# A change to a kernel

A Trainium2 kernel in raw Bass for eight cores. Each change is traced through the code before it is run; then its result is given, and at the end why.

## The inputs

From the reference program:

~~~python
D_MODEL = 1024
BATCH = 2
SEQ = 8192
DEPTH = 2
N_MEM = 256
D_A = D_MODEL // 2
D_B = D_MODEL // 2
A_KERNEL = 31
B_KERNEL = 3
D_EVEN_IN = 2 * D_A + 3 * D_B
CHUNK = 128
C_GROUPS = 8
D_C = D_MODEL
C_GROUP_DIM = D_C // C_GROUPS
XA_HEADS = 4
XA_HEAD_DIM = D_MODEL // XA_HEADS
D_FF = ((8 * D_MODEL // 3 + 255) // 256) * 256
N_EVEN = (DEPTH + 1) // 2
N_ODD = DEPTH // 2
RMS_EPS = 1e-6
LN_EPS = 1e-5
kernel_name = 'hybrid_conv_sgu_memxattn_encoder'
def setup_inputs(seed: int = 0) -> dict:
    key = jax.random.key(seed)
    ks = iter(jax.random.split(key, 40))
    def nrm(shape, scale):
        return jax.random.normal(next(ks), shape, jnp.float32) * scale
    def gain(shape):
        return 1.0 + 0.1 * jax.random.normal(next(ks), shape, jnp.float32)
    D = D_MODEL
    return {
        'x': nrm((BATCH, SEQ, D), 1.0),
        'mem': nrm((BATCH, N_MEM, D), 1.0),
        'g_mix': gain((DEPTH, D)),
        'g_xattn': gain((DEPTH, D)),
        'g_mem': gain((DEPTH, D)),
        'g_ffn': gain((DEPTH, D)),
        'g_final': gain((D,)),
        'ev_w_in': nrm((N_EVEN, D, D_EVEN_IN), D ** -0.5),
        'ev_a_conv_w': nrm((N_EVEN, A_KERNEL, D_A), A_KERNEL ** -0.5),
        'ev_a_conv_b': nrm((N_EVEN, D_A), 0.02),
        'ev_a_ln_g': gain((N_EVEN, D_A)),
        'ev_a_ln_b': nrm((N_EVEN, D_A), 0.02),
        'ev_b_conv_w': nrm((N_EVEN, B_KERNEL, D_B), B_KERNEL ** -0.5),
        'ev_b_conv_b': nrm((N_EVEN, D_B), 0.02),
        'ev_w_out': nrm((N_EVEN, D_A + D_B, D), (D_A + D_B) ** -0.5),
        'od_w_in': nrm((N_ODD, D, 2 * D_C), D ** -0.5),
        'od_c_ln_g': gain((N_ODD, D_C)),
        'od_c_ln_b': nrm((N_ODD, D_C), 0.02),
        'od_w_s': nrm((N_ODD, C_GROUPS, CHUNK, CHUNK), CHUNK ** -0.5),
        'od_b_s': gain((N_ODD, C_GROUPS, CHUNK)),
        'od_w_out': nrm((N_ODD, D_C, D), D_C ** -0.5),
        'xa_w_q': nrm((DEPTH, D, D), D ** -0.5),
        'xa_w_k': nrm((DEPTH, D, D), D ** -0.5),
        'xa_w_v': nrm((DEPTH, D, D), D ** -0.5),
        'xa_w_o': nrm((DEPTH, D, D), D ** -0.5),
        'ffn_w_gate': nrm((DEPTH, D, D_FF), D ** -0.5),
        'ffn_w_up': nrm((DEPTH, D, D_FF), D ** -0.5),
        'ffn_w_down': nrm((DEPTH, D_FF, D), D_FF ** -0.5),
    }
~~~

## The kernel

This version passes the check below. Parts that the changes do not touch are left out, as marked.

~~~python
import numpy as np
import concourse.bass as bass
import concourse.mybir as mybir
from concourse.bass_utils import run_bass_kernel_spmd
F32 = mybir.dt.float32
BF16 = mybir.dt.bfloat16
AF = mybir.ActivationFunctionType
ALU = mybir.AluOpType
NCORES = 8
D = 1024
KC = 8
SEQ = 8192
TCORE = 2048
TH = 1024
NHALF = 2
TT = 512
NTT = TH // TT
HALO = 16
XROWS = TH + 2 * HALO
DFF = 2816
FC = DFF // 128
NMEM = 256
NS = 4
WSLOT = 4096
RMS_EPS = 1e-6
# ... lines 26 to 28 left out
V_GMIX, V_GXA, V_GMEM, V_GFFN, V_GFIN = 0, 16, 32, 48, 64
V_CAW, V_CAB, V_LAG, V_LAB, V_CBW, V_CBB, V_LCG, V_LCB, NV = 72, 196, 200, 204, 208, 220, 224, 232, 240
# ... lines 31 to 38 left out
class Ring:
    def __init__(self, items):
        self.items = items
        self.i = 0
    def next(self):
        it = self.items[self.i % len(self.items)]
        self.i += 1
        return it
class Prog:
# ... lines 48 to 51 left out
        self.final_dma = set()
    def add(self, eng, fn, reads=(), writes=(), dma=None):
        o = Op()
        o.eng, o.fn, o.dma, o.need_inc, o.idx, o.dma_val = eng, fn, dma, False, None, None
# ... lines 56 to 93 left out
    def emit(self, nc, block, esem, dsem):
        def make(name):
            ops = self.streams[name]
            def body(e):
                waited = {}
                for o in ops:
                    need = {}
                    for d in o.deps:
                        if d.dma is not None:
                            key, val, h = ("d", d.dma), d.dma_val, dsem[d.dma]
                        else:
                            key, val, h = ("e", d.eng, d.idx[0]), d.idx[1], esem[(d.eng, d.idx[0])]
                        if need.get(key, (0, None))[0] < val:
                            need[key] = (val, h)
                    for key, (val, h) in need.items():
                        if key[0] == "e":
                            later = [k for k in waited if k[0] == "e" and k[1] == key[1] and k[2] > key[2]]
                            if later:
                                continue
                        if waited.get(key, 0) < val:
                            e.wait_ge(h, val)
                            waited[key] = val
                    ins = o.fn(e)
                    if o.dma is not None:
                        ins.then_inc(dsem[o.dma], 16)
                    elif o.need_inc:
                        ins.then_inc(esem[(name, o.idx[0])], 1)
# ... lines 121 to 129 left out
class Buf:
    __slots__ = ("t", "slot", "dma")
    def __init__(self, t, slot, dma=None):
        self.t = t
        self.slot = slot
        self.dma = dma
class Builder:
    def __init__(self):
        self.nc = bass.Bass("TRN2", target_bir_lowering=False)
        self.P = Prog()
        self.off = SB_BASE
# ... lines 141 to 147 left out
        self.xb = {}
        self._declare_dram()
        self._alloc()
    def sb(self, name, shape, dtype):
        sz = 4 if dtype == F32 else 2
        n = 1
        for s in shape[1:]:
            n *= s
        off = (self.off + 31) // 32 * 32
        t = self.nc.alloc_sbuf_tensor_at(name, list(shape), dtype, offset=off)
        self.off = off + n * sz
        assert self.off <= SB_LIMIT, (name, self.off)
        return t
    def _declare_dram(self):
# ... lines 162 to 172 stand in the diff
        self.od_w_out = din("od_w_out", [D, D])
        self.xa_w = {n: din("xa_w_" + n, [2, D, D]) for n in "qkvo"}
# ... lines 175 to 186 stand in the diff
        self.hTh_s = [S(f"hTh{k}") for k in range(KC)]
        self.nTh = self.sb("nTh", [128, KC, 2 * HALO], BF16)
        self.nTh_s = [S(f"nTh{k}") for k in range(KC)]
        self.ident = self.sb("ident", [128, 128], F32)
        self.ident_s = S("ident")
        self.ones = self.sb("ones", [128, 128], BF16)
        self.ones_s = S("ones")
        self.vec = self.sb("vec", [128, NV], F32)
        self.vec_s = S("vec")
        self.diagA = self.sb("diagA", [128, 4, 31, 128], BF16)
        self.diagA_s = S("diagA")
        self.diagB = self.sb("diagB", [128, 4, 3, 128], BF16)
        self.diagB_s = S("diagB")
        self.w_sT = self.sb("w_sT", [128, 8, 128], BF16)
# ... lines 201 to 213 stand in the diff
        self.small_s = S("small")
        self.epsc = self.sb("epsc", [128, 2], F32)
        self.epsc_s = S("epsc")
        u0 = self.off
        self.y = self.sb("y", [128, KC, TH], BF16)
# ... lines 219 to 229 stand in the diff
        self.a_ext_s = [S(f"a_ext{j}") for j in range(4)]
        self.ac = self.sb("ac", [128, 4, TT], F32)
        self.ac_s = [S(f"ac{j}") for j in range(4)]
        self.acb = self.sb("acb", [128, 4, TT], BF16)
# ... lines 234 to 248 stand in the diff
        self.oT = self.sb("oT", [128, KC, TH], BF16)
        self.oT_s = [[S(f"oT{k}_{t}") for t in range(NTT)] for k in range(KC)]
        self.pT = Ring([Buf(self.sb(f"pT{i}", [128, 2, TT], BF16), S(f"pT{i}")) for i in range(2)])
        self.kT = self.sb("kT", [128, KC, NMEM], BF16)
        self.kT_s = [S(f"kT{m}") for m in range(KC)]
        self.vv = self.sb("vv", [128, 2, D], BF16)
        self.vv_s = [S(f"vv{m}") for m in range(2)]
        u_end = max(u_end, self.off)
# ... lines 257 to 267 stand in the diff
        self.ps = [nc.alloc_psum_tensor(f"ps{i}", [128, TT], F32) for i in range(8)]
        self.ps_s = [S(f"ps{i}") for i in range(8)]
    def bank(self):
        for _ in range(16):
            b = self.bank_i % 8
            self.bank_i += 1
            if b in self.reserved:
                continue
            sl = self.ps_s[b]
            if sl.w is not None and not sl.r:
                continue
            return b
        raise RuntimeError("no free PSUM bank")
    def push(self, key, fn, lag=2):
        self.dq.append((fn, key, self.tickc + lag))
    def tick(self, n=None):
        self.tickc += 1
        n = self.tick_n if n is None else n
        while n > 0 and self.dq and self.dq[0][2] <= self.tickc:
            self.dq.pop(0)[0]()
            n -= 1
    def want(self, key):
        while any(e[1] == key for e in self.dq):
            self.dq.pop(0)[0]()
# ... lines 292 to 300 left out
    def norm_job(self, key, src_k, src_s, n, gcol, dst_k, dst_s):
        P = self.P
        st = {"b": None, "cnt": 0, "r": None}
        def sq(k):
            if st["b"] is None:
                st["b"] = self.bank()
                self.reserved.add(st["b"])
            b = st["b"]
            ps = self.ps[b]
            first, last = st["cnt"] == 0, st["cnt"] == KC - 1
            st["cnt"] += 1
            q = self.sqr.next()
            P.add("act", lambda e: e.activation(out=q.t[:, 0:n], in_=src_k(k), func=AF.Square),
                  reads=[src_s[k]], writes=[q.slot])
            P.add("pe", lambda e: e.matmul(ps[:, 0:n], lhsT=self.ones[:, :], rhs=q.t[:, 0:n], start=first, stop=last),
                  reads=[q.slot, self.ones_s], writes=[self.ps_s[b]])
        def rstd():
            assert st["cnt"] == KC
            st["r"] = self.rstd_bc(st["b"], n, 1.0 / D, RMS_EPS)
            self.reserved.discard(st["b"])
        def scale(k):
            r = st["r"]
            P.add("dve", lambda e: e.scalar_tensor_tensor(out=dst_k(k), in0=src_k(k),
                                                          scalar=self.vec[:, gcol + k:gcol + k + 1],
                                                          in1=r.t[:, 0:n], op0=ALU.mult, op1=ALU.mult),
                  reads=[src_s[k], r.slot, self.vec_s], writes=[dst_s[k]])
# ... lines 327 to 345 stand in the diff
        ps = self.ps[b]
        np_ = len(pairs)
        def fn(e):
            ins = None
            for i, (l, r) in enumerate(pairs):
                ins = e.matmul(ps[:, 0:n], lhsT=l, rhs=r, start=(i == 0), stop=(i == np_ - 1))
            return ins
        o = self.P.add("pe", fn, reads=reads, writes=[self.ps_s[b]])
        self.tick()
        return o
    def ld(self, w2d, c0, cw, kc, after=()):
# ... lines 357 to 360 left out
        src = w2d[:, c0:c0 + cw].rearrange("(k p) c -> p k c", p=128)
        self.P.add("pool", lambda e: e.dma_start(out=view, in_=src), reads=list(after), writes=[self.wbuf_s[i]],
                   dma=f"w{i}")
        return view, self.wbuf_s[i]
    def rstd_bc(self, b, n, scale, eps, extra_sub=None):
        ps = self.ps[b]
# ... lines 367 to 385 left out
    def rsqrt_small(self, src, dst, tmp, scale, eps):
        ec = 0 if eps == RMS_EPS else 1
        self.P.add("act", lambda e: e.activation(out=tmp, in_=src, func=AF.Ln, scale=scale,
                                                 bias=self.epsc[:, ec:ec + 1]),
                   reads=[self.small_s, self.epsc_s], writes=[self.small_s])
        self.P.add("act", lambda e: e.activation(out=dst, in_=tmp, func=AF.Exp, scale=-0.5),
                   reads=[self.small_s], writes=[self.small_s])
    def linear(self, slab, slab_s, mloc, kc, rhs_k, rhs_s, n):
        b = self.bank()
        pairs = [(slab[:, k, mloc * 128:(mloc + 1) * 128], rhs_k(k)) for k in range(kc)]
# ... lines 396 to 409 stand in the diff
                m = s_ * (cw // 128) + ml
# ... lines 411 to 420 stand in the diff
            sl1 = self.ld(w2d, 512, 512, kc)
            block(sl0[0], sl0[1], 0, 512, 0)
            block(sl1[0], sl1[1], 1, 512, 0)
            block(sl0[0], sl0[1], 0, 512, 1)
            block(sl1[0], sl1[1], 1, 512, 1)
        else:
            for s_ in range(D // 128):
# ... lines 428 to 436 stand in the diff
        P.add("sp", lambda e: e.dma_start(out=self.vec[:, :], in_=self.vecs), writes=[self.vec_s], dma="vec")
        P.add("pool", lambda e: e.memset(self.ident[:, :], 0.0), writes=[self.ident_s])
        P.add("pool", lambda e: e.affine_select(out=self.ident[:, :], in_=self.ident[:, :], pattern=[[-1, 128]],
                                                compare_op=ALU.not_equal, fill=1.0, base=0, channel_multiplier=1),
              reads=[self.ident_s], writes=[self.ident_s])
        P.add("pool", lambda e: e.memset(self.ones[:, :], 1.0), writes=[self.ones_s])
        P.add("pool", lambda e: e.memset(self.epsc[:, 0:1], RMS_EPS), writes=[self.epsc_s])
# ... lines 444 to 474 stand in the diff
                                       start=True, stop=True),
              reads=[self.w_sT_s, self.ones_s], writes=[self.ps_s[b2]])
        for gl in range(4):
            g = half * 4 + gl
            P.add("dve", lambda e, g=g, gl=gl: e.scalar_tensor_tensor(
                out=self.sgb[:, g, :], in0=ps2[:, gl * 128:(gl + 1) * 128],
                scalar=self.vec[:, V_LCB + g:V_LCB + g + 1], in1=self.sgb[:, g, :], op0=ALU.mult, op1=ALU.add),
                reads=[self.ps_s[b2], self.vec_s, self.sgb_s], writes=[self.sgb_s])
    def setup_diag(self, js, with_b, after=()):
        P = self.P
        for j in js:
            for k0 in range(0, 31, 4):
                nk = min(4, 31 - k0)
                c0 = V_CAW + j * 31 + k0
                P.add("pool", lambda e, j=j, k0=k0, nk=nk, c0=c0: e.tensor_tensor(
# ... lines 490 to 492 left out
                    op=ALU.mult), reads=[self.ident_s, self.vec_s] + list(after), writes=[self.diagA_s])
        if with_b:
            for j in range(4):
                P.add("pool", lambda e, j=j: e.tensor_tensor(
                    out=self.diagB[:, j, :, :],
# ... lines 498 to 660 stand in the diff
        tiles = [(tt, TT) for tt in range(NTT)] + [(-1, 2 * HALO)]
        def rhs_of(tt):
            if tt >= 0:
                self.want(("n", tt))
                sl = slice(tt * TT, (tt + 1) * TT)
# ... lines 666 to 681 left out
        for tt, n in tiles:
# ... lines 683 to 703 left out
        for tt in range(NTT):
# ... lines 705 to 707 left out
            for j in range(4):
                b = self.bank()
                pairs = [(self.diagA[:, j, k, :], self.a_ext[:, j, tt * TT + k + 1:tt * TT + k + 1 + TT])
# ... lines 711 to 733 left out
            msq = self.t32.next()
            P.add("dve", lambda e, mean=mean, msq=msq: e.tensor_tensor(out=msq.t[:, :], in0=mean.t[:, :],
                                                                      in1=mean.t[:, :], op=ALU.mult),
                  reads=[mean.slot], writes=[msq.slot])
# ... lines 738 to 744 stand in the diff
                      reads=[self.ac_s[j], mean.slot], writes=[self.ac_s[j]])
                P.add("dve", lambda e, j=j, rstd=rstd: e.tensor_tensor(out=self.ac[:, j, :], in0=self.ac[:, j, :],
                                                                      in1=rstd.t[:, :], op=ALU.mult),
                      reads=[self.ac_s[j], rstd.slot], writes=[self.ac_s[j]])
                P.add("act", lambda e, j=j, sl=sl: e.activation(
                    out=self.y[:, j, sl], in_=self.ac[:, j, :], func=AF.Silu,
                    scale=self.vec[:, V_LAG + j:V_LAG + j + 1], bias=self.vec[:, V_LAB + j:V_LAB + j + 1]),
# ... lines 752 to 755 left out
        for tt, n in tiles:
            for j in range(4):
# ... lines 758 to 764 left out
                if tt >= 0:
                    c0 = 1 + tt * TT
# ... lines 767 to 775 left out
        for tt in range(NTT):
# ... lines 777 to 791 left out
        self.proj_residual(self.ev_w_out, self.y, self.y_s, KC, nxt=V_GXA)
    def l1_mixer(self):
        P = self.P
# ... lines 795 to 798 left out
        sm = self.small
        mv = sm[:, 0:8].rearrange("p (c two) -> p c two", two=2)
        for tt in range(NTT):
            self.want(("n", tt))
            for cc in range(4):
                c = tt * 4 + cc
                for fh in range(2):
                    b = self.bank()
                    slab, ss = sv[fh]
                    pairs = [(self.nT[:, k, c * 128:(c + 1) * 128], slab[:, k, :]) for k in range(KC)]
# ... lines 809 to 812 left out
                st = self.t32.next()
# ... lines 814 to 823 left out
            P.add("act", lambda e: e.activation(out=sm[:, 12:16], in_=sm[:, 8:12], func=AF.Exp, scale=-0.5),
                  reads=[self.small_s], writes=[self.small_s])
            for cc in range(4):
                c = tt * 4 + cc
                P.add("dve", lambda e, cc=cc, c=c: e.tensor_scalar(
# ... lines 829 to 834 stand in the diff
                slab, ss = su[g // 4]
                bs = self.bank()
                ps = self.ps[bs]
                def fn(e, ps=ps, tt=tt, g=g):
                    ins = None
                    for cc in range(4):
                        c = tt * 4 + cc
                        ins = e.matmul(ps[:, cc * 128:(cc + 1) * 128], lhsT=self.v_ln[:, c, g * 128:(g + 1) * 128],
                                       rhs=self.w_sT[:, g, :], start=True, stop=True)
                    return ins
# ... lines 845 to 862 left out
        self.proj_residual(self.od_w_out, self.y, self.y_s, KC, nxt=V_GXA + 8)
    def xattn(self, l):
        P = self.P
        sm = self.small
        wk, wv = self.xa_w["k"][l], self.xa_w["v"][l]
        for s in range(2):
# ... lines 869 to 875 stand in the diff
        for s in range(2):
            slab, ss = self.ld(wv, s * 512, 512, KC)
# ... lines 878 to 884 stand in the diff
        wq = self.xa_w["q"][l]
        for s in range(2):
            slab, ss = self.ld(wq, s * 512, 512, KC)
            for tt in range(NTT):
                self.want(("n", tt))
                sl = slice(tt * TT, (tt + 1) * TT)
# ... lines 891 to 900 left out
        def stage_a(i):
            hh, tt = its[i]
            sl = slice(tt * TT, (tt + 1) * TT)
            pT = pTs[i] = self.pT.next()
            for mc in range(2):
                b = self.bank()
                pairs = [(self.kT[:, 2 * hh + hc, mc * 128:(mc + 1) * 128], self.qT[:, 2 * hh + hc, sl])
# ... lines 908 to 913 left out
        def stage_b(i):
# ... lines 915 to 926 left out
            for oc in range(2):
                b = self.bank()
                f0 = (2 * hh + oc) * 128
                pairs = [(self.vv[:, mc, f0:f0 + 128], pT.t[:, mc, :]) for mc in range(2)]
# ... lines 931 to 940 left out
    def ffn(self, l):
        P = self.P
        wg, wu, wd = self.ffn_w_gate[l], self.ffn_w_up[l], self.ffn_w_down[l]
        for s in range(6):
# ... lines 945 to 947 left out
            for tt in range(NTT):
                self.want(("n", tt))
                sl = slice(tt * TT, (tt + 1) * TT)
                for fl in range(cw // 128):
# ... lines 952 to 956 left out
                    t = self.t32.next()
                    P.add("act", lambda e, t=t, bg=bg: e.activation(out=t.t[:, :], in_=self.ps[bg][:, :], func=AF.Silu),
                          reads=[self.ps_s[bg]], writes=[t.slot])
                    P.add("dve", lambda e, t=t, bu=bu, f=f, sl=sl: e.tensor_tensor(
# ... lines 961 to 968 stand in the diff
        for s in old_slots:
            if s.w is not None:
                ws.append(s.w)
            for k, r in s.r.items():
                rs[(k, id(r))] = r
        for n in new_slots:
            for i, w in enumerate(ws):
                n.r[("fw", i)] = w
            for k, r in rs.items():
                n.r[("fr",) + k] = r
    def flat(self, *groups):
        out = []
        for g in groups:
            if isinstance(g, Slot):
                out.append(g)
            else:
                for x in g:
                    out.extend(self.flat(x))
# ... lines 987 to 1020 stand in the diff
                elif name.startswith("xa"):
# ... lines 1022 to 1037 stand in the diff
        from contextlib import ExitStack
        with ExitStack() as st:
            neps = self.P.assign()
            esem = {(e, i): st.enter_context(nc.semaphore(f"s_{e}{i}")) for e in Prog.ENGS for i in range(neps[e])}
            dsem = {n: st.enter_context(nc.semaphore("d_" + n)) for n in dma_names}
# ... lines 1043 to 1053 left out
def _host_inputs(inp):
    f = lambda a: np.ascontiguousarray(np.asarray(a, np.float32))
    x = f(inp["x"])
    mem = f(inp["mem"])
    vec = np.zeros((128, NV), np.float32)
# ... lines 1059 to 1070 left out
    vec[:, V_LAG:V_LAG + 4] = _fm(inp["ev_a_ln_g"][0])
    vec[:, V_LAB:V_LAB + 4] = _fm(inp["ev_a_ln_b"][0])
    vec[:, V_CBB:V_CBB + 4] = _fm(inp["ev_b_conv_b"][0])
    vec[:, V_LCG:V_LCG + 8] = _fm(inp["od_c_ln_g"][0])
# ... lines 1075 to 1081 stand in the diff
        "ffn_w_gate": f(inp["ffn_w_gate"]), "ffn_w_up": f(inp["ffn_w_up"]), "ffn_w_down": f(inp["ffn_w_down"]),
    }
# ... lines 1084 to 1100 stand in the diff
    nc = _get_program()
    in_maps = _host_inputs(inputs)
    res = run_bass_kernel_spmd(nc, in_maps, core_ids=list(range(NCORES)))
# ... lines 1104 to 1108 stand in the diff
~~~

## The check

Each version is built for the chip and then run in the instruction-level simulator with its race detector on. The run must end, and the outputs must be finite and agree with the reference within bounds. A version can fail by a data race, a semaphore race, a deadlock, NaN or inf, wrong values, a read of memory that it has not written, or a refusal by the build. The simulator fills memory that was never written with NaN and refuses most reads of bytes that still belong to an earlier tile. The race detector takes semaphore waits and drains, with what follows from them, as order. Queue order serves between TensorE's matmuls and transposes, except in the row-tile case below; on another engine it does not order a compute instruction's write after an earlier compute instruction's read, whatever the distance. It also counts as data races, when nothing orders them, two engines on one PSUM bank and 32-partition quadrant, reads included; two matmuls from different row tiles of one tiling mode into one bank and quadrant; and two Pool instructions in which different Q7 cores both read or both write the same 16 partitions, the cores being counted from each operand's start partition. A wait on an engine's compute instruction covers its earlier compute instructions. Most reads of SBUF or PSUM bytes last written under another tensor's name are refused, padding included.

## Change 1, to the kernel above

~~~diff
--- before.py
+++ after.py
@@ -162,11 +162,11 @@
         nc = self.nc
         def din(name, shape):
             return nc.dram_tensor(name, list(shape), F32, kind="ExternalInput").ap()
-        self.x_in = din("x_in", [NHALF, XROWS, D])
-        self.mem = din("mem", [NMEM, D])
+        self.x_in = din("x_in", [NHALF, D, XROWS])
+        self.mem = din("mem", [D, NMEM])
         self.vecs = din("vecs", [128, NV])
         self.lnc = din("lnc", [3, D])
-        self.od_w_s = din("od_w_s", [8, 128, 128])
+        self.od_w_s = din("od_w_s", [128, 8, 128])
         self.ev_w_in = din("ev_w_in", [D, 2560])
         self.ev_w_out = din("ev_w_out", [D, D])
         self.od_w_in = din("od_w_in", [D, 2048])
@@ -175,12 +175,12 @@
         self.ffn_w_gate = din("ffn_w_gate", [2, D, DFF])
         self.ffn_w_up = din("ffn_w_up", [2, D, DFF])
         self.ffn_w_down = din("ffn_w_down", [2, DFF, D])
-        self.out = nc.dram_tensor("out", [TCORE, D], F32, kind="ExternalOutput").ap()
+        self.out = nc.dram_tensor("out", [D, TCORE], F32, kind="ExternalOutput").ap()
     def _alloc(self):
         nc = self.nc
         S = Slot
-        self.hT = self.sb("hT", [128, KC, TH], F32)
-        self.hT_s = [[S(f"hT{k}_{t}") for t in range(NTT)] for k in range(KC)]
+        self.hb = [self.sb(f"hT{i}", [128, KC, TT], F32) for i in range(3)]
+        self.hb_s = [[S(f"hT{i}_{k}") for k in range(KC)] for i in range(3)]
         self.nT = self.sb("nT", [128, KC, TH], BF16)
         self.nT_s = [[S(f"nT{k}_{t}") for t in range(NTT)] for k in range(KC)]
         self.hTh = self.sb("hTh", [128, KC, 2 * HALO], F32)
@@ -201,13 +201,11 @@
         self.w_sT_s = S("w_sT")
         self.wbuf = [self.sb(f"wbuf{i}", [128, WSLOT], BF16) for i in range(NS)]
         self.wbuf_s = [S(f"wbuf{i}") for i in range(NS)]
-        self.xs = Ring([Buf(self.sb(f"xs{i}", [128, D], F32), S(f"xs{i}"), f"xs{i}") for i in range(3)])
         self.sqr = Ring([Buf(self.sb(f"sq{i}", [128, TT], BF16), S(f"sq{i}")) for i in range(4)])
         self.rsr = Ring([Buf(self.sb(f"rs{i}", [128, TT], F32), S(f"rs{i}")) for i in range(2)])
         self.t32 = Ring([Buf(self.sb(f"t32_{i}", [128, TT], F32), S(f"t32_{i}")) for i in range(4)])
         self.memnT = self.sb("memnT", [128, 2, KC, NMEM], BF16)
-        self.memnT_s = S("memnT")
-        self.junk_s = S("junk")
+        self.memnT_s = [S("memnT0"), S("memnT1")]
         self.sgb = self.sb("sgb", [128, 8, 128], F32)
         self.sgb_s = S("sgb")
         self.small = self.sb("small", [128, 16], F32)
@@ -219,11 +217,8 @@
         self.y_s = [[S(f"y{k}_{t}") for t in range(NTT)] for k in range(KC)]
         u1 = self.off
         self.off = u0
-        self.mst = self.sb("mst", [128, 2, D], F32)
-        self.mst_s = [S(f"mst{i}") for i in range(2)]
-        self.wst = self.sb("wst", [128, 2, 512], F32)
-        self.wst_s = [S(f"wst{i}") for i in range(2)]
-        self.junk = self.sb("junk", [128, D], BF16)
+        self.mst = self.sb("mst", [128, KC, NMEM], F32)
+        self.mst_s = S("mst")
         assert self.off <= u1
         self.off = u1
         self.a_ext = self.sb("a_ext", [128, 4, XROWS], BF16)
@@ -234,15 +229,14 @@
         self.acb_s = [S(f"acb{j}") for j in range(4)]
         self.sqa = self.sb("sqa", [128, 4, TT], BF16)
         self.sqa_s = [S(f"sqa{j}") for j in range(4)]
-        self.xh = self.sb("xh", [2 * HALO, D], F32)
-        self.xh_s = S("xh")
         u_end = self.off
         self.off = u1
         self.v_ln = self.sb("v_ln", [128, 8, D], BF16)
         self.v_ln_s = [S(f"v_ln{c}") for c in range(8)]
+        u_end = max(u_end, self.off)
+        self.off = u0
         self.vg4 = self.sb("vg4", [128, 4, D], F32)
         self.vg4_s = [S(f"vg4_{c}") for c in range(4)]
-        u_end = max(u_end, self.off)
         self.off = u0
         self.qT = self.sb("qT", [128, KC, TH], BF16)
         self.qT_s = [[S(f"qT{k}_{t}") for t in range(NTT)] for k in range(KC)]
@@ -257,11 +251,6 @@
         self.off = u0
         self.hid = self.sb("hid", [128, FC, TH], BF16)
         self.hid_s = [[S(f"hid{f}_{t}") for t in range(NTT)] for f in range(FC)]
-        u_end = max(u_end, self.off)
-        self.off = u0
-        self.nf = [self.sb(f"nf{t}", [128, KC, TT], F32) for t in range(NTT)]
-        self.nf_s = [[S(f"nf{t}_{k}") for k in range(KC)] for t in range(NTT)]
-        self.os = Ring([Buf(self.sb(f"os{i}", [128, D], F32), S(f"os{i}"), f"os{i}") for i in range(4)])
         u_end = max(u_end, self.off)
         self.off = u_end
         self.union_slot = S("union")
@@ -327,19 +316,40 @@
         class J:
             pass
         j = J()
-        j.key, j.sq, j.rstd, j.scale = key, sq, rstd, scale
+        j.key, j.sq, j.rstd, j.scale, j.st = key, sq, rstd, scale, st
+        def scale_with(other, k):
+            st["r"] = other.st["r"]
+            scale(k)
+        j.scale_with = scale_with
         return j
     def push_finish(self, j, lag):
         self.push(j.key, j.rstd, lag)
         for k in range(0, KC, 2):
             self.push(j.key, lambda k=k: (j.scale(k), j.scale(k + 1)), lag)
-    def main_job(self, tt, gcol, final=False):
+    def main_job(self, h, tt, gcol):
+        hb, hs = self.htile(h, tt)
         sl = slice(tt * TT, (tt + 1) * TT)
-        if final:
-            return self.norm_job(("n", tt), lambda k: self.hT[:, k, sl], [self.hT_s[k][tt] for k in range(KC)], TT,
-                                 gcol, lambda k: self.nf[tt][:, k, :], self.nf_s[tt])
-        return self.norm_job(("n", tt), lambda k: self.hT[:, k, sl], [self.hT_s[k][tt] for k in range(KC)], TT,
+        return self.norm_job(("n", tt), lambda k: hb[:, k, :], hs, TT,
                              gcol, lambda k: self.nT[:, k, sl], [self.nT_s[k][tt] for k in range(KC)])
+    def final_job(self, h, tt):
+        hb, hs = self.htile(h, tt)
+        return self.norm_job(("f", tt), lambda k: hb[:, k, :], hs, TT, V_GFIN, lambda k: hb[:, k, :], hs)
+    def htile(self, h, tt):
+        i = (2 * h + tt) % 3
+        return self.hb[i], self.hb_s[i]
+    def push_final(self, j, h, tt):
+        self.push(j.key, j.rstd, 1)
+        hb, hs = self.htile(h, tt)
+        c0 = h * TH + tt * TT
+        def piece(k):
+            j.scale(k)
+            j.scale(k + 1)
+            self.P.add("sp", lambda e: e.dma_start(
+                out=self.out[k * 128:(k + 2) * 128, c0:c0 + TT].rearrange("(k p) c -> p k c", p=128),
+                in_=hb[:, k:k + 2, :]), reads=[hs[k], hs[k + 1]], dma=f"os{k // 2}_{h}{tt}")
+            self.P.final_dma.add(f"os{k // 2}_{h}{tt}")
+        for k in range(0, KC, 2):
+            self.push(j.key, lambda k=k: piece(k), 1)
     def union_switch(self, new_slots):
         pass
     def mm_group(self, b, pairs, n, reads):
@@ -396,14 +406,14 @@
         self.mm_group(b, pairs, n, reads=[slab_s] + list(rhs_s))
         return b
     def residual_add(self, b, m, tt):
-        sl = slice(tt * TT, (tt + 1) * TT)
+        hb, hs = self.htile(self.h, tt)
         ps = self.ps[b]
-        self.P.add("dve", lambda e: e.tensor_tensor(out=self.hT[:, m, sl], in0=self.hT[:, m, sl], in1=ps[:, :],
-                                                    op=ALU.add),
-                   reads=[self.ps_s[b], self.hT_s[m][tt]], writes=[self.hT_s[m][tt]])
+        self.P.add("dve", lambda e: e.tensor_tensor(out=hb[:, m, :], in0=hb[:, m, :], in1=ps[:, :], op=ALU.add),
+                   reads=[self.ps_s[b], hs[m]], writes=[hs[m]])
     def proj_residual(self, w2d, src, src_s, kc, nxt=None, final=False):
         lag = 2 if kc == KC else 1
-        jobs = [self.main_job(tt, nxt, final) for tt in range(NTT)] if nxt is not None else None
+        h = self.h
+        jobs = [self.final_job(h, tt) if final else self.main_job(h, tt, nxt) for tt in range(NTT)]
         def block(slab, ss, s_, cw, tt):
             sl = slice(tt * TT, (tt + 1) * TT)
             for ml in range(cw // 128):
@@ -411,10 +421,12 @@
                 b = self.linear(slab, ss, ml, kc, lambda k, sl=sl: src[:, k, sl],
                                 [src_s[k][tt] for k in range(kc)], TT)
                 self.residual_add(b, m, tt)
-                if jobs is not None:
-                    j = jobs[tt]
-                    self.push(j.key, lambda j=j, m=m: j.sq(m), lag)
-                    if m == KC - 1 and not final:
+                j = jobs[tt]
+                self.push(j.key, lambda j=j, m=m: j.sq(m), lag)
+                if m == KC - 1:
+                    if final:
+                        self.push_final(j, h, tt)
+                    else:
                         self.push_finish(j, lag)
         if kc == KC:
             sl0 = self.ld(w2d, 0, 512, kc)
@@ -428,9 +440,8 @@
                 slab, ss = self.ld(w2d, s_ * 128, 128, kc)
                 for tt in range(NTT):
                     block(slab, ss, s_, 128, tt)
-                    if jobs is not None and not final and s_ == KC - 1 and tt == 0:
+                    if not final and s_ == KC - 1 and tt == 0:
                         self.want(jobs[0].key)
-        return jobs
     def setup(self):
         P = self.P
         nc = self.nc
@@ -444,31 +455,16 @@
         P.add("pool", lambda e: e.memset(self.epsc[:, 1:2], LN_EPS), reads=[self.epsc_s], writes=[self.epsc_s])
     def setup_dma(self):
         P = self.P
-        for mc in range(2):
-            P.add("sp", lambda e, mc=mc: e.dma_start(out=self.mst[:, mc, :], in_=self.mem[mc * 128:(mc + 1) * 128, :]),
-                  writes=[self.mst_s[mc]], dma=f"mst{mc}")
-        for half in range(2):
-            P.add("sp", lambda e, half=half: e.dma_start(
-                out=self.wst[:, half, :].rearrange("p (g q) -> p g q", q=128),
-                in_=self.od_w_s[half * 4:(half + 1) * 4].rearrange("g p q -> p g q")),
-                writes=[self.wst_s[half]], dma=f"wst{half}")
+        P.add("sp", lambda e: e.dma_start(out=self.mst[:, :, :], in_=self.mem.rearrange("(k p) m -> p k m", p=128)),
+              writes=[self.mst_s], dma="mst")
         P.add("sp", lambda e: e.dma_start(out=self.sgb[:, :, :].rearrange("p g q -> p (g q)"),
                                           in_=self.lnc[2, :].partition_broadcast(128)),
               writes=[self.sgb_s], dma="sgb")
     def setup_ws(self, half):
         P = self.P
-        b = self.bank()
-        ps = self.ps[b]
-        def fn(e):
-            ins = None
-            for i in range(4):
-                ins = e.transpose(ps[:, i * 128:(i + 1) * 128], self.wst[:, half, i * 128:(i + 1) * 128],
-                                  self.ident[:, :])
-            return ins
-        P.add("pe", fn, reads=[self.wst_s[half], self.ident_s], writes=[self.ps_s[b]])
-        P.add("act", lambda e: e.activation(
-            out=self.w_sT[:, half * 4:(half + 1) * 4, :], in_=ps[:, :].rearrange("p (g q) -> p g q", q=128),
-            func=AF.Copy), reads=[self.ps_s[b]], writes=[self.w_sT_s])
+        if half == 0:
+            P.add("pool", lambda e: e.dma_start(out=self.w_sT[:, :, :], in_=self.od_w_s), writes=[self.w_sT_s],
+                  dma="w_s")
         b2 = self.bank()
         ps2 = self.ps[b2]
         P.add("pe", lambda e: e.matmul(ps2[:, :], lhsT=self.ones[:, :], rhs=self.w_sT[:, half * 4:(half + 1) * 4, :],
@@ -498,163 +494,38 @@
                     in0=self.ident[:, :].unsqueeze(1).to_broadcast([128, 3, 128]),
                     in1=self.vec[:, V_CBW + j * 3:V_CBW + (j + 1) * 3].unsqueeze(2).to_broadcast([128, 3, 128]),
                     op=ALU.mult), reads=[self.ident_s, self.vec_s], writes=[self.diagB_s])
-    def setup_mem(self, mc):
-        P = self.P
-        sm = self.small
-        x = self.mst[:, mc, :]
-        xs_ = self.mst_s[mc]
-        c0 = 4 + mc * 4
-        P.add("act", lambda e: e.activation(out=self.junk[:, :], in_=x, func=AF.Square, accum_out=sm[:, c0:c0 + 1]),
-              reads=[xs_], writes=[self.junk_s, self.small_s])
-        self.rsqrt_small(sm[:, c0:c0 + 1], sm[:, c0 + 2:c0 + 3], sm[:, c0 + 1:c0 + 2], 1.0 / D, RMS_EPS)
-        P.add("dve", lambda e: e.tensor_scalar(out=x, in0=x, scalar1=sm[:, c0 + 2:c0 + 3], scalar2=None, op0=ALU.mult),
-              reads=[xs_, self.small_s], writes=[xs_])
-        for hf in range(2):
-            b = self.bank()
-            ps = self.ps[b]
-            def fn(e, ps=ps, hf=hf):
-                ins = None
-                for i in range(4):
-                    dc = hf * 4 + i
-                    ins = e.transpose(ps[:, i * 128:(i + 1) * 128], self.mst[:, mc, dc * 128:(dc + 1) * 128],
-                                      self.ident[:, :])
-                return ins
-            P.add("pe", fn, reads=[xs_, self.ident_s], writes=[self.ps_s[b]])
-            for l in range(2):
-                gc = V_GMEM + l * 8 + hf * 4
-                P.add("dve", lambda e, ps=ps, l=l, hf=hf, gc=gc: e.tensor_tensor(
-                    out=self.memnT[:, l, hf * 4:(hf + 1) * 4, mc * 128:(mc + 1) * 128],
-                    in0=ps[:, :].rearrange("p (a b) -> p a b", b=128),
-                    in1=self.vec[:, gc:gc + 4].unsqueeze(2).to_broadcast([128, 4, 128]), op=ALU.mult),
-                    reads=[self.ps_s[b], self.vec_s], writes=[self.memnT_s])
-    def x_dma(self, h, tb):
-        x = self.xs.next()
-        self.xb[(h, tb)] = x
-        self.P.add("sp", lambda e: e.dma_start(out=x.t[:, :], in_=self.x_in[h, tb * 128:(tb + 1) * 128, :]),
-                   writes=[x.slot], dma=x.dma)
-    def load_prefetch(self, h):
-        for tb in range(3):
-            self.x_dma(h, tb)
-    def load_x(self, h, st=None, fence=None, norm1=None):
-        P = self.P
-        def tile(tb):
-            x = self.xb.pop((h, tb))
-            tt = tb // 4
-            for hf in range(2):
-                b = self.bank()
-                ps = self.ps[b]
-                def fn(e, ps=ps, hf=hf):
-                    ins = None
-                    for i in range(4):
-                        dc = hf * 4 + i
-                        ins = e.transpose(ps[:, i * 128:(i + 1) * 128], x.t[:, dc * 128:(dc + 1) * 128],
-                                          self.ident[:, :])
-                    return ins
-                P.add("pe", fn, reads=[x.slot, self.ident_s], writes=[self.ps_s[b]])
-                dst = self.hT[:, hf * 4:(hf + 1) * 4, tb * 128:(tb + 1) * 128]
-                src = ps[:, :].rearrange("p (a b) -> p a b", b=128)
-                wr = [self.hT_s[hf * 4 + i][tt] for i in range(4)]
-                if (tb + hf) % 2 == 0 and not (st is not None and tb >= 4):
-                    P.add("act", lambda e, dst=dst, src=src: e.activation(out=dst, in_=src, func=AF.Copy),
-                          reads=[self.ps_s[b]], writes=wr)
-                else:
-                    P.add("dve", lambda e, dst=dst, src=src: e.tensor_copy(out=dst, in_=src),
-                          reads=[self.ps_s[b]], writes=wr)
-            if tb + 3 < TH // 128:
-                self.x_dma(h, tb + 3)
-        def halo_dma():
-            P.add("sp", lambda e: e.dma_start(out=self.xh[:, :], in_=self.x_in[h, TH:XROWS, :]),
-                  writes=[self.xh_s], dma="xh")
-        def halo():
-            b = self.bank()
-            ps = self.ps[b]
-            def fn(e):
-                ins = None
-                for dc in range(KC):
-                    ins = e.transpose(ps[:, dc * 32:(dc + 1) * 32], self.xh[:, dc * 128:(dc + 1) * 128],
-                                      self.ident[0:32, 0:32])
-                return ins
-            P.add("pe", fn, reads=[self.xh_s, self.ident_s], writes=[self.ps_s[b]])
-            P.add("dve", lambda e: e.tensor_copy(out=self.hTh[:, :, :],
-                                                 in_=ps[:, 0:256].rearrange("p (a b) -> p a b", b=32)),
-                  reads=[self.ps_s[b]], writes=self.hTh_s)
-        if st is None:
-            self.load_prefetch(h)
-            halo_dma()
-        for tb in range(4):
-            tile(tb)
-            self.tick()
-        j0 = self.main_job(0, V_GMIX)
-        j1 = self.main_job(1, V_GMIX)
+    def setup_mem(self):
+        ms = [self.mst_s] * KC
+        jobs = [self.norm_job("setup", lambda k: self.mst[:, k, :], ms, NMEM, V_GMEM + l * 8,
+                              lambda k, l=l: self.memnT[:, l, k, :], [self.memnT_s[l]] * KC) for l in range(2)]
+        j0, j1 = jobs
+        for k in range(KC):
+            self.push("setup", lambda k=k: j0.sq(k), 6)
+        self.push("setup", j0.rstd, 6)
+        for k in range(KC):
+            self.push("setup", lambda k=k: (j0.scale(k), j1.scale_with(j0, k)), 6)
+    def x_dma(self, h, tt):
+        hb, hs = self.htile(h, tt)
+        for k in range(0, KC, 2):
+            self.P.add("sp", lambda e, k=k: e.dma_start(
+                out=hb[:, k:k + 2, :],
+                in_=self.x_in[h, k * 128:(k + 2) * 128, tt * TT:(tt + 1) * TT].rearrange("(k p) c -> p k c", p=128)),
+                writes=[hs[k], hs[k + 1]], dma=f"x{k // 2}_{h}{tt}")
+    def halo_dma(self, h):
+        self.P.add("sp", lambda e: e.dma_start(
+            out=self.hTh[:, :, :], in_=self.x_in[h, :, TH:XROWS].rearrange("(k p) c -> p k c", p=128)),
+            writes=self.hTh_s, dma="xh")
+    def load_x(self, h, tt):
+        j = self.main_job(h, tt, V_GMIX)
+        for k in range(KC):
+            self.push(j.key, lambda k=k: j.sq(k), 1)
+        self.push_finish(j, 1)
+    def load_halo(self):
         jh = self.norm_job("halo", lambda k: self.hTh[:, k, :], self.hTh_s, 2 * HALO, V_GMIX,
                            lambda k: self.nTh[:, k, :], self.nTh_s)
-        k0, k1 = j0.key, j1.key
-        if st is not None:
-            for k in range(KC):
-                self.push(k0, lambda k=k: j0.sq(k), 0)
-            self.push(k0, norm1, 0)
-            self.push(k0, j0.rstd, 0)
-            self.push(k0, lambda: (j0.scale(0), j0.scale(1), j0.scale(2), j0.scale(3)), 0)
-            self.push(k0, lambda: (j0.scale(4), j0.scale(5), j0.scale(6), j0.scale(7)), 0)
-            for f in st:
-                self.push(k0, f, 0)
-            self.push(k0, fence, 0)
-            self.push(k0, halo_dma, 0)
-            for tb in range(4, 8):
-                self.push(k1, lambda tb=tb: tile(tb), 0)
-        else:
-            for k in range(4):
-                self.push(k0, lambda k=k: j0.sq(k), 0)
-            self.push(k1, lambda: tile(4), 0)
-            for k in range(4, 8):
-                self.push(k0, lambda k=k: j0.sq(k), 0)
-            self.push(k1, lambda: tile(5), 0)
-            self.push(k0, j0.rstd, 0)
-            self.push(k0, lambda: (j0.scale(0), j0.scale(1), j0.scale(2), j0.scale(3)), 0)
-            self.push(k1, lambda: tile(6), 0)
-            self.push(k0, lambda: (j0.scale(4), j0.scale(5), j0.scale(6), j0.scale(7)), 0)
-            self.push(k1, lambda: tile(7), 0)
-        for k in range(KC):
-            self.push(k1, lambda k=k: j1.sq(k), 1)
-        self.push_finish(j1, 1)
-        self.push("halo", halo, 0)
         for k in range(KC):
             self.push("halo", lambda k=k: jh.sq(k), 1)
         self.push_finish(jh, 1)
-    def store_norm(self, j, drain=True):
-        if drain:
-            self.want(j.key)
-        j.rstd()
-        for k in range(KC):
-            j.scale(k)
-    def store_pieces(self, h, act_tiles=()):
-        P = self.P
-        def piece(tt, tb):
-            x = self.os.next()
-            for hf in range(2):
-                b = self.bank()
-                ps = self.ps[b]
-                def fn(e, ps=ps, hf=hf):
-                    ins = None
-                    for i in range(4):
-                        dc = hf * 4 + i
-                        ins = e.transpose(ps[:, i * 128:(i + 1) * 128], self.nf[tt][:, dc, tb * 128:(tb + 1) * 128],
-                                          self.ident[:, :])
-                    return ins
-                rd = [self.nf_s[tt][hf * 4 + i] for i in range(4)]
-                P.add("pe", fn, reads=rd + [self.ident_s], writes=[self.ps_s[b]])
-                dst = x.t[:, hf * 512:(hf + 1) * 512]
-                if hf == 0 or tt in act_tiles:
-                    P.add("act", lambda e, dst=dst, ps=ps: e.activation(out=dst, in_=ps[:, :], func=AF.Copy),
-                          reads=[self.ps_s[b]], writes=[x.slot])
-                else:
-                    P.add("dve", lambda e, dst=dst, ps=ps: e.tensor_copy(out=dst, in_=ps[:, :]),
-                          reads=[self.ps_s[b]], writes=[x.slot])
-            r0 = h * TH + tt * TT + tb * 128
-            P.add("sp", lambda e: e.dma_start(out=self.out[r0:r0 + 128, :], in_=x.t[:, :]),
-                  reads=[x.slot], dma=x.dma)
-        P.final_dma.update(b.dma for b in self.os.items)
-        return [lambda tt=tt, tb=tb: piece(tt, tb) for tt in range(NTT) for tb in range(4)]
     def l0_mixer(self):
         P = self.P
         W = self.ev_w_in
@@ -738,7 +609,7 @@
             rstd = self.rstd_bc(b2, TT, 1.0 / 512, LN_EPS, extra_sub=msq)
             if tt == 0:
                 self.want("setup")
-                self.phase_fence(self.mst_s + self.wst_s + [self.junk_s], self.flat(self.y_s))
+                self.phase_fence([self.mst_s], self.flat(self.y_s))
             for j in range(4):
                 P.add("dve", lambda e, j=j, mean=mean: e.tensor_tensor(out=self.ac[:, j, :], in0=self.ac[:, j, :],
                                                                       in1=mean.t[:, :], op=ALU.subtract),
@@ -829,6 +700,7 @@
                     out=self.v_ln[:, c, :], in0=self.vg4[:, cc, :], scalar1=sm[:, 2 * cc:2 * cc + 1],
                     scalar2=sm[:, 12 + cc:13 + cc], op0=ALU.subtract, op1=ALU.mult),
                     reads=[self.vg4_s[cc], self.small_s], writes=[self.v_ln_s[c]])
+        self.phase_fence(self.vg4_s, self.flat(self.y_s))
         for tt in range(NTT):
             sl = slice(tt * TT, (tt + 1) * TT)
             for g in range(8):
@@ -869,7 +741,7 @@
             slab, ss = self.ld(wk, s * 512, 512, KC)
             for ml in range(4):
                 m = s * 4 + ml
-                b = self.linear(slab, ss, ml, KC, lambda k: self.memnT[:, l, k, :], [self.memnT_s], NMEM)
+                b = self.linear(slab, ss, ml, KC, lambda k: self.memnT[:, l, k, :], [self.memnT_s[l]], NMEM)
                 P.add("act", lambda e, b=b, m=m: e.activation(out=self.kT[:, m, :], in_=self.ps[b][:, 0:NMEM],
                                                               func=AF.Copy),
                       reads=[self.ps_s[b]], writes=[self.kT_s[m]])
@@ -878,7 +750,7 @@
             for mc in range(2):
                 b = self.bank()
                 pairs = [(self.memnT[:, l, k, mc * 128:(mc + 1) * 128], slab[:, k, :]) for k in range(KC)]
-                self.mm_group(b, pairs, TT, reads=[ss, self.memnT_s])
+                self.mm_group(b, pairs, TT, reads=[ss, self.memnT_s[l]])
                 P.add("act", lambda e, b=b, mc=mc, s=s: e.activation(out=self.vv[:, mc, s * 512:(s + 1) * 512],
                                                                      in_=self.ps[b][:, :], func=AF.Copy),
                       reads=[self.ps_s[b]], writes=[self.vv_s[mc]])
@@ -961,8 +833,12 @@
                         out=self.hid[:, f, sl], in0=self.ps[bu][:, :], in1=t.t[:, :], op=ALU.mult),
                         reads=[self.ps_s[bu], t.slot], writes=[self.hid_s[f][tt]])
         if l == 0:
-            return self.proj_residual(wd, self.hid, self.hid_s, FC, nxt=V_GMIX + 8)
-        return self.proj_residual(wd, self.hid, self.hid_s, FC, nxt=V_GFIN, final=True)
+            self.proj_residual(wd, self.hid, self.hid_s, FC, nxt=V_GMIX + 8)
+            return
+        if self.h + 1 < NHALF:
+            self.load_x(self.h + 1, 0)
+            self.load_halo()
+        self.proj_residual(wd, self.hid, self.hid_s, FC, final=True)
     def phase_fence(self, old_slots, new_slots):
         ws = []
         rs = {}
@@ -987,34 +863,35 @@
         return out
     def build(self):
         nc = self.nc
-        S_l0 = self.flat(self.a_ext_s, self.y_s, self.ac_s, self.acb_s, self.sqa_s, self.xh_s)
+        S_l0 = self.flat(self.a_ext_s, self.y_s, self.ac_s, self.acb_s, self.sqa_s)
         S_l1 = self.flat(self.v_ln_s, self.vg4_s, self.y_s)
         S_xa = self.flat(self.qT_s, self.oT_s, [b.slot for b in self.pT.items], self.kT_s, self.vv_s)
         S_ff = self.flat(self.hid_s)
-        S_fn = self.flat(self.nf_s, [b.slot for b in self.os.items])
+        phases = [("l0", S_l0), ("xa0", S_xa), ("ff0", S_ff), ("l1", S_l1), ("xa1", S_xa), ("ff1", S_ff)]
         self.setup()
-        prev = None
-        st = None
+        self.x_dma(0, 0)
+        self.halo_dma(0)
+        self.x_dma(0, 1)
+        self.setup_dma()
+        self.x_dma(1, 0)
+        self.h = 0
+        self.load_x(0, 0)
+        self.load_x(0, 1)
+        self.load_halo()
+        self.setup_mem()
+        for i in range(2):
+            self.push("setup", lambda i=i: self.setup_ws(i), 6)
+        prev = S_l0
         for h in range(NHALF):
-            phases = [("l0", S_l0), ("xa0", S_xa), ("ff0", S_ff), ("l1", S_l1), ("xa1", S_xa), ("ff1", S_ff)]
-            if st is None:
-                self.load_x(h)
-            else:
-                self.load_x(h, st, lambda: self.phase_fence(S_fn, S_l0),
-                            lambda j=jobs[1]: self.store_norm(j, drain=False))
-            if h == 0:
-                self.setup_dma()
-                for i in range(2):
-                    self.push("setup", lambda i=i: self.setup_mem(i), 6)
-                for i in range(2):
-                    self.push("setup", lambda i=i: self.setup_ws(i), 6)
-            prev = S_l0
-            jobs = None
+            self.h = h
             for name, slots in phases:
                 if slots is not prev:
                     self.phase_fence(prev, slots)
                 prev = slots
                 if name == "l0":
+                    if h > 0:
+                        self.push(("n", 1), lambda h=h: self.x_dma(h, 1), 1)
+                        self.load_x(h, 1)
                     self.l0_mixer()
                 elif name == "l1":
                     self.l1_mixer()
@@ -1022,16 +899,8 @@
                     self.xattn(int(name[2]))
                 else:
                     if name == "ff1" and h + 1 < NHALF:
-                        self.load_prefetch(h + 1)
-                    jobs = self.ffn(int(name[2]))
-            self.phase_fence(prev, S_fn)
-            prev = S_fn
-            self.store_norm(jobs[0])
-            if h + 1 == NHALF:
-                self.store_norm(jobs[1])
-            st = self.store_pieces(h, act_tiles=(0, 1) if h + 1 < NHALF else (0,))
-        for f in st:
-            f()
+                        self.halo_dma(h + 1)
+                    self.ffn(int(name[2]))
         self.flush()
         assert not self.reserved, self.reserved
         dma_names = sorted(self.P.dma_cnt.keys())
@@ -1075,7 +944,7 @@
     vec[:, V_LCB:V_LCB + 8] = _fm(inp["od_c_ln_b"][0])
     lnc = np.stack([f(inp["od_c_ln_g"])[0], f(inp["od_c_ln_b"])[0], f(inp["od_b_s"])[0].reshape(-1)], 0)
     shared = {
-        "vecs": vec, "lnc": np.ascontiguousarray(lnc), "od_w_s": f(inp["od_w_s"])[0],
+        "vecs": vec, "lnc": np.ascontiguousarray(lnc), "od_w_s": np.ascontiguousarray(f(inp["od_w_s"])[0].transpose(2, 0, 1)),
         "ev_w_in": f(inp["ev_w_in"])[0], "ev_w_out": f(inp["ev_w_out"])[0],
         "od_w_in": f(inp["od_w_in"])[0], "od_w_out": f(inp["od_w_out"])[0],
         "xa_w_q": f(inp["xa_w_q"]), "xa_w_k": f(inp["xa_w_k"]), "xa_w_v": f(inp["xa_w_v"]), "xa_w_o": f(inp["xa_w_o"]),
@@ -1084,17 +953,17 @@
     in_maps = []
     for c in range(NCORES):
         b, s0 = c // 4, (c % 4) * TCORE
-        xin = np.zeros((NHALF, XROWS, D), np.float32)
+        xin = np.zeros((NHALF, D, XROWS), np.float32)
         for h in range(NHALF):
             t0 = s0 + h * TH
-            xin[h, :TH] = x[b, t0:t0 + TH]
+            xin[h, :, :TH] = x[b, t0:t0 + TH].T
             lo = max(t0 - HALO, 0)
-            xin[h, TH + HALO - (t0 - lo):TH + HALO] = x[b, lo:t0]
+            xin[h, :, TH + HALO - (t0 - lo):TH + HALO] = x[b, lo:t0].T
             hi = min(t0 + TH + HALO, SEQ)
-            xin[h, TH + HALO:TH + HALO + (hi - t0 - TH)] = x[b, t0 + TH:hi]
+            xin[h, :, TH + HALO:TH + HALO + (hi - t0 - TH)] = x[b, t0 + TH:hi].T
         m = dict(shared)
         m["x_in"] = xin
-        m["mem"] = mem[b]
+        m["mem"] = np.ascontiguousarray(mem[b].T)
         in_maps.append(m)
     return in_maps
 def kernel(**inputs):
@@ -1104,5 +973,5 @@
     out = np.empty((2, SEQ, D), np.float32)
     for c in range(NCORES):
         b, s0 = c // 4, (c % 4) * TCORE
-        out[b, s0:s0 + TCORE] = np.asarray(res.results[c]["out"])
+        out[b, s0:s0 + TCORE] = np.asarray(res.results[c]["out"]).T
     return out
~~~

### Trace

**Step 1. Inventory.**
- DRAM: `x_in`, `mem` and `out` become feature-major, and `od_w_s` becomes [128, 8, 128].
- `_alloc`: `hT` becomes three `hb` tiles. `xs`, `wst`, `junk`, `xh`, `nf` and `os` go. `mst` is reshaped, `memnT_s` becomes two slots, and `vg4` moves to `u0`.
- Norm jobs gain `scale_with`, `final_job`, `htile` and `push_final`.
- `residual_add` and `proj_residual` use `htile(self.h, tt)`.
- `setup_ws` and `setup_mem` lose the PE transposes, `setup_dma` loses the `wst` loads; `w_sT` is filled by a casting Pool DMA.
- `load_x`, `x_dma`, `halo_dma` and `load_halo` are rewritten; the store code is removed.
- `l0_mixer` changes its fence, `l1_mixer` gains one, and xattn reads `memnT_s[l]`.
- `ffn` queues the next half early, and `build` is reordered.
- The host transposes inputs and outputs.

**Step 2. Layouts.** `x_in[h, k*128:(k+2)*128, tt*TT:(tt+1)*TT]` rearranged gives [128, 2, 512], matching `hb[:, k:k+2, :]`. The halo slice [1024, 32] gives [128, 8, 32], matching `hTh`. `mem` [1024, 256] gives [128, 8, 256], matching `mst`. In each, partition p of chunk k is feature 128k+p, as the old transposes produced. The old `w_sT` held [q, g, p] from `od_w_s[g, p, q]`; the host's `transpose(2, 0, 1)` gives [q, g, p]. The host undoes the output with `.T`. At t0 = 0 the left halo assigns a width-0 slice to a width-0 slice. Layouts agree.

**Step 3. Casting DMA.** `w_sT` is BF16 and `od_w_s` is F32, and the DMA is on `pool`. The Trainium skill's DMA page allows a cast only on the GpSimd path, which this is. The x, halo, mst and out DMAs on `sp` are F32 to F32. Legal.

**Step 4. Space.** Persistent: `hT` 32768 becomes 3 × 16384 = 49152, so +16384; `xs` gives back 12288; net +4096. Old union maximum: `y` + `v_ln` + `vg4` = 49152, equal to `nf` + `os`. New: `hid` 22 × 1024 × 2 = 45056; xa 16384 + 16384 + 4096 + 4096 + 4096 = 45056; l1 32768; l0 16384 + 8448 + 8192 + 4096 + 4096 = 41216. The union falls by 4096, so the end stays where it was. `mst` is 8192 bytes against `assert self.off <= u1` at 16384. It fits.

**Step 5. Does a tile get overwritten while live?** `htile`: (0,0) is 0, (0,1) is 1, (1,0) is 2, (1,1) is 3 % 3 = 0. `x_dma(1, 0)` at the start fills tile 2, which half 0 never uses. `x_dma(1, 1)` fills tile 0, which half 0 stores from. Its entry is pushed in the `l0` branch of h = 1, after `push_final` pushed all `f` pieces in ff1; `dq` is popped only from its head, so the stores are added first. Each store has `reads=[hs[k], hs[k + 1]]` and each load `writes=[hs[k], hs[k + 1]]`, so the load depends on the store. Both issue from `sp`, and the skill says one queue does not order two DMAs. `emit` waits for a dependency with `d.dma` through `dsem[d.dma]`. The filtering of dependencies inside `add` is left out and is not guessed at; the printed lines carry the edge.

**Step 6. DMA semaphores.** `x{k // 2}_{h}{tt}` and `os{k // 2}_{h}{tt}` give 16 names each, each used once, so no two DMAs in flight share one. With `w0` to `w3`, `vec`, `sgb`, `mst`, `w_s` and `xh` the list is about 41. `xh` is used twice; the second load rewrites `hTh_s`, whose slots had the first load as writer and the halo jobs as readers. The epoch count of `esem` is left out; nothing printed comes near the 256 on the core, of which some are reserved. Each `os` name enters `final_dma` in `piece`, and `flush` empties the queue before emission.

**Step 7. Final norm in place.** `final_job` has source and destination `hb[:, k, :]`. All eight `sq` run before `rstd` (`assert st["cnt"] == KC`), and `scale` follows. For tt = 0, `sq(7)` is pushed after `residual_add(b, 7, 0)`, then `rstd` and the pieces. In `piece(k)`, chunks k and k+1 are scaled and then stored, with k a parameter, so no late binding. Correct.

**Step 8. Early load for h = 1.** In `ffn(1)` of h = 0, `load_x(1, 0)` is queued after every gate and up matmul that reads `nT` has been added; its `scale` writes `nT_s[k][0]` and thus waits for those reads. `halo_dma(1)` comes after the first half's halo job was drained. Queue order at the boundary: n0, halo, f0 and f1, x_dma(1,1), n1. `want(("n", 1))` in l0 drains them all. `residual_add` takes `self.h` when called directly, still 0 in ff1, while `main_job` takes h explicitly. No mixing of halves.

**Step 9. Rings and banks.** Can `rsr`, with two buffers, lose a held value? `setup` jobs sit behind n0, n1 and halo. Between `j0.rstd` and the last `scale_with`, the printed l0 code calls `rstd_bc` at most once, at tt = 0, before `want("setup")`. If instead `want` runs `j0.rstd` after that call, the setup takes the other buffer and l0's `rstd` survives. The inside of `rstd_bc` is left out; with one `rsr` buffer a call this holds. Reserved banks: one for a FIFO job, two when f0 and f1, or n0 and n1 in ff0, interleave. `bank()` has six left.

**Step 10. Memory norm.** `j0.sq` covers `mst` chunks 0 to 7 with n = 256; `j1` never opens a bank, as `scale_with` borrows `j0.st["r"]`. Gains are `V_GMEM` and `V_GMEM + 8`. Each k writes `memnT[:, l, k, :]`; the readers wait on the last DVE writer, which covers the earlier ones. `self.phase_fence([self.mst_s], self.flat(self.y_s))` follows `want("setup")`, so all reads of `mst` are recorded. No address above `u1` overlaps `mst`.

**Step 11. `vg4` over `y`.** Both are 16384 bytes at `u0`; `v_ln` starts at `u1`. The loops over tt = 0 and 1 finish with the `v_ln` write from `vg4`, then the new fence gives `y` the writers and readers of `vg4`. Does its `n.r[("fw", i)]` overwrite earlier entries? Yes, keys 0 to 3 from the ff0 fence are replaced. The `vg4` slots got the full ff0 fence themselves, so their writers follow all the `hid` accesses, and `y` follows the `vg4` writers. Likewise in l0 of h = 1, key 0 is replaced by the mst DMA, but later DVE writers of `hid` remain in keys 1 onward, and a later DVE wait covers the earlier. The `y` bytes are rewritten before the printed output projection reads them.

**Step 12. Phases and deadlock.** `prev` now carries `S_ff` into h = 1, so `phase_fence(S_ff, S_l0)` runs before l0. Every wait points to an operation added earlier, the DMA for `w_sT` included: it is added just before the matmul that reads it. No cycle arises.

**Step 13. Weighing.** No fault was found. The riskiest access is `x_dma(1, 1)` into the tile being stored; the store's `reads=[hs[k], hs[k + 1]]` with the `dsem` wait closes it. The next is `vg4` under `y`, closed by the added fence. Residual doubt lies in the hidden parts of `add` and `rstd_bc`. The forecast is a pass.

Verdict before the run: it passes the check (chance of passing: 84 in 100).

### Result

The version passed the check. It also gave the right result on a Trainium2 chip.

## Why change 1 passed

A near version failed with a semaphore race:

~~~text
SemaphoreRace: SP (I-15666) increments semaphore 120:d_x0_0 from 16 to 32 and is not ordered after Activation (I-10287)'s wait for it >= 16, which can be met by SP (I-15655) (incremented it to 16) and also by this update: on hardware the wait may pass after either.
~~~

From that version to this one:

~~~diff
--- before.py
+++ after.py
@@ -347,6 +347,6 @@
             self.P.add("sp", lambda e: e.dma_start(
                 out=self.out[k * 128:(k + 2) * 128, c0:c0 + TT].rearrange("(k p) c -> p k c", p=128),
-                in_=hb[:, k:k + 2, :]), reads=[hs[k], hs[k + 1]], dma=f"os{k // 2}")
-            self.P.final_dma.add(f"os{k // 2}")
+                in_=hb[:, k:k + 2, :]), reads=[hs[k], hs[k + 1]], dma=f"os{k // 2}_{h}{tt}")
+            self.P.final_dma.add(f"os{k // 2}_{h}{tt}")
         for k in range(0, KC, 2):
             self.push(j.key, lambda k=k: piece(k), 1)
@@ -511,5 +511,5 @@
                 out=hb[:, k:k + 2, :],
                 in_=self.x_in[h, k * 128:(k + 2) * 128, tt * TT:(tt + 1) * TT].rearrange("(k p) c -> p k c", p=128)),
-                writes=[hs[k], hs[k + 1]], dma=f"x{k // 2}_{tt}")
+                writes=[hs[k], hs[k + 1]], dma=f"x{k // 2}_{h}{tt}")
     def halo_dma(self, h):
         self.P.add("sp", lambda e: e.dma_start(
~~~

The place most likely to break is the loading of three tiles at the start. `build` issues `self.x_dma(0, 0)` and later `self.x_dma(1, 0)`. `htile` gives them tiles 0 and 2, so no slot orders the second load after readers of the first. Nothing needs to order the data, but a shared semaphore would be met by either load.

The line that keeps this right is `dma=f"x{k // 2}_{h}{tt}"`. The near version had `f"x{k // 2}_{tt}"`, so both loads' first piece used `d_x0_0`. Its message names I-15655 (to 16) and I-15666 (16 to 32). Counted from I-15655 itself up to, but not including, I-15666 there are four pieces, the halo, four pieces, `mst` and `sgb`: 11 SP DMAs, which matches the difference of 11. Activation I-10287 is likely the first Square on `hb` tile 0.

The rule is in the message: a wait for 16 that the later update can also meet is a race when that update is ordered neither after the wait nor after the increment that the wait counted. The Trainium skill's DMA page gives the hazard on the chip: two DMAs in flight on one semaphore can fill the count before the first has landed. It asks for one semaphore per in-flight slot.

`xh` is still used twice, but its second load writes `self.hTh_s`, whose earlier readers it must wait for.

The trace in hindsight. Step 6 decided it: it counted 16 `x` and 16 `os` names, "each used once", and explained why the reuse of `xh` is ordered. The near run failed on a reused `x` name; its message says nothing of the `os` names.

The sums recount: 49152 to 45056 for the union, 4096 more persistent, about 41 DMA semaphores.

Step 6 did not discuss the reused `w0` to `w3`. Steps 5 and 12 rested on left-out dependency code in `add`, and step 9 on `rstd_bc` taking "one `rsr` buffer a call". The pass, in the simulator and on the chip, settles that these doubts do no harm here; it does not show the hidden lines.

To carry over. When a change prefetches into several tiles by DMA, check that each semaphore name distinguishes all loads that can be in flight together, since loads into different tiles have no slot dependency to order their increments.
